# A change to a kernel

A Trainium2 kernel in Tile for eight cores. Each change is traced through the code before it is run; then its result is given, and at the end why.

## The reference

~~~python
import math
import jax, jax.numpy as jnp
from jax import lax
import numpy as np
D_MODEL = 1024
BATCH = 1
SEQ = 1024
DEPTH = 1
CHUNK = 64
Q_BLOCK = 128
HEAD_DIM = 64
DA_HEADS = 4
DA_VDIM = 2 * HEAD_DIM
DA_QK_WIDTH = DA_HEADS * 2 * HEAD_DIM
DA_WIDTH = DA_HEADS * DA_VDIM
SB_HEADS = 8
SB_WIDTH = SB_HEADS * HEAD_DIM
MIX_WIDTH = DA_WIDTH + SB_WIDTH
IN_WIDTH = 2 * DA_QK_WIDTH + DA_WIDTH + 3 * SB_WIDTH
ROPE_THETA = 500000.0
ROPE_DIM = HEAD_DIM // 4
PEER_HEADS = 8
PEER_QDIM = 256
PEER_HALF = PEER_QDIM // 2
N_KEYS = 128
N_EXPERTS = N_KEYS * N_KEYS
PEER_TOPK = 16
PEER_TOKEN_BLOCK = 128
EPS = 1e-6
kernel_name = "hybrid_diffattn_stickbreaking_peer"
def rmsnorm(x, g):
    xf = x.astype(jnp.float32)
    return xf * lax.rsqrt(jnp.mean(xf * xf, axis=-1, keepdims=True) + EPS) * g.astype(jnp.float32)
def rope_tables(seq):
    pos = jnp.arange(seq, dtype=jnp.float32)
    inv_freq = 1.0 / (ROPE_THETA ** (jnp.arange(0, ROPE_DIM, 2, dtype=jnp.float32) / ROPE_DIM))
    ang = pos[:, None] * inv_freq[None, :]
    return jnp.cos(ang), jnp.sin(ang)
def partial_rope(t, cos, sin):
    half = ROPE_DIM // 2
    t1 = t[..., :half]
    t2 = t[..., half:ROPE_DIM]
    return jnp.concatenate([t1 * cos - t2 * sin, t2 * cos + t1 * sin, t[..., ROPE_DIM:]], axis=-1)
def diff_attention(q, k, v, lam, sub_g, lambda_init):
    seq = q.shape[3]
    scale = HEAD_DIM ** -0.5
    outs = []
    for i in range(seq // Q_BLOCK):
        q0 = i * Q_BLOCK
        kend = q0 + Q_BLOCK
        s = jnp.einsum('bhcqd,bhckd->bhcqk', q[:, :, :, q0:kend], k[:, :, :, :kend]) * scale
        qpos = jnp.arange(q0, kend)
        kpos = jnp.arange(kend)
        mask = (kpos[None, :] // CHUNK) <= (qpos[:, None] // CHUNK)
        p = jax.nn.softmax(jnp.where(mask, s, -jnp.inf), axis=-1)
        w = p[:, :, 0] - lam * p[:, :, 1]
        outs.append(jnp.einsum('bhqk,bhkd->bhqd', w, v[:, :, :kend]))
    o = jnp.concatenate(outs, axis=2)
    return rmsnorm(o, sub_g) * (1.0 - lambda_init)
def stick_breaking_attention(q, k, v):
    seq = q.shape[2]
    scale = HEAD_DIM ** -0.5
    outs = []
    for i in range(seq // Q_BLOCK):
        q0 = i * Q_BLOCK
        kend = q0 + Q_BLOCK
        z = jnp.einsum('bhqd,bhkd->bhqk', q[:, :, q0:kend], k[:, :, :kend]) * scale
        qpos = jnp.arange(q0, kend)
        kpos = jnp.arange(kend)
        mask = kpos[None, :] < qpos[:, None]
        log_keep = jnp.where(mask, jax.nn.log_sigmoid(-z), 0.0)
        suffix = lax.cumsum(log_keep, axis=z.ndim - 1, reverse=True)
        log_a = jax.nn.log_sigmoid(z) + (suffix - log_keep)
        a = jnp.where(mask, jnp.exp(log_a), 0.0)
        outs.append(jnp.einsum('bhqk,bhkd->bhqd', a, v[:, :, :kend]))
    return jnp.concatenate(outs, axis=2)
def peer(xn, wq, keys, u, v):
    b, s, d = xn.shape
    t = b * s
    xt = xn.reshape(t, d)
    q = (xt @ wq.astype(jnp.float32)).reshape(t, PEER_HEADS, 2, PEER_HALF)
    sc = jnp.einsum('thcd,hcnd->thcn', q, keys.astype(jnp.float32))
    v1, i1 = lax.top_k(sc[:, :, 0], PEER_TOPK)
    v2, i2 = lax.top_k(sc[:, :, 1], PEER_TOPK)
    cand = (v1[..., :, None] + v2[..., None, :]).reshape(t, PEER_HEADS, PEER_TOPK * PEER_TOPK)
    best, ci = lax.top_k(cand, PEER_TOPK)
    e = (jnp.take_along_axis(i1, ci // PEER_TOPK, axis=-1) * N_KEYS
         + jnp.take_along_axis(i2, ci % PEER_TOPK, axis=-1))
    g = jax.nn.softmax(best, axis=-1)
    nb = t // PEER_TOKEN_BLOCK
    xb = xt.reshape(nb, PEER_TOKEN_BLOCK, d)
    eb = e.reshape(nb, PEER_TOKEN_BLOCK, PEER_HEADS * PEER_TOPK)
    gb = g.reshape(nb, PEER_TOKEN_BLOCK, PEER_HEADS * PEER_TOPK)
    def block(args):
        xx, ee, gg = args
        hid = jnp.einsum('td,tkd->tk', xx, u[ee].astype(jnp.float32))
        act = jax.nn.gelu(hid, approximate=False) * gg
        return jnp.einsum('tk,tkd->td', act, v[ee].astype(jnp.float32))
    out = lax.map(block, (xb, eb, gb))
    return out.reshape(b, s, d)
def setup_float32(seed: int = 0) -> dict:
    key = jax.random.key(0)
    ks = jax.random.split(key, 12)
    f32 = jnp.float32
    nrm = lambda k, shp, sc: jax.random.normal(k, shp, f32) * sc
    return {
        "x": nrm(ks[0], (BATCH, SEQ, D_MODEL), 1.0),
        "norm1_g": 1.0 + nrm(ks[1], (DEPTH, D_MODEL), 0.02),
        "w_in": nrm(ks[2], (DEPTH, D_MODEL, IN_WIDTH), D_MODEL ** -0.5),
        "da_qk_norm_g": 1.0 + nrm(ks[3], (DEPTH, 2, HEAD_DIM), 0.02),
        "da_lambda": nrm(ks[4], (DEPTH, 4, HEAD_DIM), 0.1),
        "da_subln_g": 1.0 + nrm(ks[5], (DEPTH, DA_VDIM), 0.02),
        "w_out": nrm(ks[6], (DEPTH, MIX_WIDTH, D_MODEL), MIX_WIDTH ** -0.5),
        "norm2_g": 1.0 + nrm(ks[7], (DEPTH, D_MODEL), 0.02),
        "peer_wq": nrm(ks[8], (DEPTH, D_MODEL, PEER_HEADS * PEER_QDIM), D_MODEL ** -0.5),
        "peer_keys": nrm(ks[9], (DEPTH, PEER_HEADS, 2, N_KEYS, PEER_HALF), PEER_HALF ** -0.5),
        "peer_u": nrm(ks[10], (DEPTH, N_EXPERTS, D_MODEL), D_MODEL ** -0.5),
        "peer_v": nrm(ks[11], (DEPTH, N_EXPERTS, D_MODEL), PEER_HEADS ** -0.5),
    }
def reference_float32(x, norm1_g, w_in, da_qk_norm_g, da_lambda, da_subln_g, w_out, norm2_g,
              peer_wq, peer_keys, peer_u, peer_v):
    b, s, _ = x.shape
    cos, sin = rope_tables(s)
    splits = [DA_QK_WIDTH, 2 * DA_QK_WIDTH, 2 * DA_QK_WIDTH + DA_WIDTH,
              2 * DA_QK_WIDTH + DA_WIDTH + SB_WIDTH, 2 * DA_QK_WIDTH + DA_WIDTH + 2 * SB_WIDTH]
    h_res = x.astype(jnp.float32)
    for l in range(DEPTH):
        lambda_init = 0.8 - 0.6 * math.exp(-0.3 * l)
        hn = rmsnorm(h_res, norm1_g[l])
        proj = hn @ w_in[l].astype(jnp.float32)
        qa, ka, va, qb, kb, vb = jnp.split(proj, splits, axis=-1)
        qa = qa.reshape(b, s, DA_HEADS, 2, HEAD_DIM).transpose(0, 2, 3, 1, 4)
        ka = ka.reshape(b, s, DA_HEADS, 2, HEAD_DIM).transpose(0, 2, 3, 1, 4)
        va = va.reshape(b, s, DA_HEADS, DA_VDIM).transpose(0, 2, 1, 3)
        qa = partial_rope(rmsnorm(qa, da_qk_norm_g[l, 0]), cos, sin)
        ka = partial_rope(rmsnorm(ka, da_qk_norm_g[l, 1]), cos, sin)
        lp = da_lambda[l].astype(jnp.float32)
        lam = jnp.exp(jnp.sum(lp[0] * lp[1])) - jnp.exp(jnp.sum(lp[2] * lp[3])) + lambda_init
        oa = diff_attention(qa, ka, va, lam, da_subln_g[l], lambda_init)
        qb = qb.reshape(b, s, SB_HEADS, HEAD_DIM).transpose(0, 2, 1, 3)
        kb = kb.reshape(b, s, SB_HEADS, HEAD_DIM).transpose(0, 2, 1, 3)
        vb = vb.reshape(b, s, SB_HEADS, HEAD_DIM).transpose(0, 2, 1, 3)
        ob = stick_breaking_attention(qb, kb, vb)
        mix = jnp.concatenate([oa.transpose(0, 2, 1, 3).reshape(b, s, DA_WIDTH),
                               ob.transpose(0, 2, 1, 3).reshape(b, s, SB_WIDTH)], axis=-1)
        h_res = h_res + mix @ w_out[l].astype(jnp.float32)
        h_res = h_res + peer(rmsnorm(h_res, norm2_g[l]), peer_wq[l], peer_keys[l], peer_u[l], peer_v[l])
    return h_res.astype(x.dtype)
_drawn_inputs = setup_float32
def setup_float32(seed=0):
    import zlib
    import numpy as np
    out = dict(_drawn_inputs(seed))
    spreads = {}
    factors = {'da_lambda': 126.824, 'da_subln_g': 2.898, 'norm2_g': 4.259}
    for name, (base, spread) in spreads.items():
        noise = np.random.default_rng([zlib.crc32(name.encode()), seed]).standard_normal(out[name].shape)
        drawn = base * np.exp(spread * noise) if base else spread * noise
        out[name] = __import__('jax').numpy.asarray(drawn.astype(out[name].dtype))
    for name, factor in factors.items():
        out[name] = (out[name] * factor).astype(out[name].dtype)
    return out
def setup_inputs():
    return {k: jnp.asarray(v).astype(jnp.bfloat16) for k, v in setup_float32(0).items()}
def reference(**inputs):
    out = reference_float32(**{k: v.astype(jnp.float32) for k, v in inputs.items()})
    return jax.tree.map(lambda v: v.astype(jnp.bfloat16), out)
~~~

## The kernel

This version passes the check below. Parts that the changes do not touch are left out, as marked.

~~~python
import math
from contextlib import ExitStack
import ml_dtypes
import numpy as np
from concourse import bass, mybir
from concourse.kernels.custom_comms.mesh import (
    tile_mesh_allgather_device,
    tile_mesh_alltoall_device,
    tile_mesh_reducescatter_device,
)
BF = mybir.dt.bfloat16
F32 = mybir.dt.float32
U32 = mybir.dt.uint32
I32 = mybir.dt.int32
AF = mybir.ActivationFunctionType
OP = mybir.AluOpType
AX = mybir.AxisListType
GROUPS = [list(range(8))]
EPS = 1e-6
NEG = -1e30
def input_shard_spec():
    ax = ("core_a", "core_b", "hbm")
    return {
        "peer_u": (None, ax, None),
        "peer_v": (None, ax, None),
    }
# ... lines 27 to 62 left out
def kernel(tc, ins, outs):
# ... lines 64 to 67 left out
    pu = ins["peer_u"][0]
    pv = ins["peer_v"][0]
    cdata, dmdata, csl, csdata, rowdata, offs = _consts()
    cdram = nc.inline_tensor(cdata, name="kconsts")
# ... lines 72 to 74 left out
    hdram = nc.dram_tensor("hres_scratch", [128, 1024], F32)
    ncc = cdata.shape[1]
    sy, sc, ve, te, gp = nc.sync, nc.scalar, nc.vector, nc.tensor, nc.gpsimd
    pid = nc.sync.partition_id()
    with ExitStack() as st:
        pers = st.enter_context(tc.sbuf_pool(name="pers", bufs=1))
        cst = pers.tile([128, ncc], BF, name="cst")
        def C(name, lo=0, hi=None):
            a, b = csl[name]
            return cst[:, a + lo : (b if hi is None else a + hi)]
        uT = pers.tile([128, 8, 2048], BF, name="uT")
        wq = pers.tile([128, 8, 2048], BF, name="wq", tag="wqv")
        keysT = pers.tile([128, 1, 2048], BF, name="keysT")
        xn2T = pers.tile([128, 8, 128], BF, name="xn2T")
        hres = pers.tile([128, 1024], F32, name="hres")
        small = pers.tile([128, 64], F32, name="small")
        irep = pers.tile([128, 128, 16], BF, name="irep")
        epsb = pers.tile([128, 1], F32, name="epsb")
        ve.memset(epsb[:], EPS)
        sc.preload_act_table_set("natural_log_exp_and_others")
        with tc.sbuf_pool(name="att", bufs=1) as att, tc.sbuf_pool(name="att2", bufs=2) as att2, tc.psum_pool(name="psa", bufs=2) as psp:
            def ps2(dt=F32, n=1024):
                return psp.tile([128, n], dt, name="ps", tag="ps")
            def ps1(dt=F32, n=512):
                return psp.tile([128, n], dt, name="po", tag="po", bufs=4)
            def ps1b():
                return psp.tile([128, 512], F32, name="pa", tag="ps")
            def pst():
                return psp.tile([128, 512], BF, name="pt", tag="ps")
            g1 = att.tile([128, 8], BF, name="g1")
            gqk = att.tile([128, 1], BF, name="gqk")
            wS = att.tile([128, 8, 448], BF, name="wS")
            xT = pers.tile([128, 8, 1024], BF, name="xT", tag="xa")
            lpt = att.tile([128, 256], BF, name="lpt")
            subg = att.tile([128, 128], BF, name="subg")
            g2row = att.tile([128, 1024], BF, name="g2row")
            onesd = att.tile([128, 128], BF, name="onesd")
            wrm = att.tile([128, 512], BF, name="wrm")
            csT = att.tile([128, 2, 1024], F32, name="csT", tag="t_cs")
            xown = att.tile([128, 1024], BF, name="xown")
            wo = att.tile([128, 8, 1024], BF, name="wo")
            a2rs = att.tile([128, 8, 64], BF, name="a2rs")
            a2rd = att.tile([128, 8, 128], BF, name="a2rd")
            ve.memset(onesd[:], 1.0 / 1024)
            ve.memset(wrm[:], 0.0)
            qa = att.tile([128, 1024], BF, name="qa")
            ka = att.tile([128, 1024], BF, name="ka")
# ... lines 122 to 136 left out
            def load_w(o, n, s):
                sy.dma_start(
                    out=wS[:, :, o : o + n],
                    in_=w_in[:, bass.ds(s, n)].rearrange("(c p) n -> p c n", p=128),
                )
            for t in range(2):
                for o, n, s in cols[2 - 2 * t : 4 - 2 * t]:
                    load_w(o, n, s)
                sy.dma_start_transpose(out=xT[:, :, t * 512 : t * 512 + 512], in_=x[t * 512 : t * 512 + 512, :])
            sy.dma_start(out=cst[:], in_=cdram[:, :])
            for o, n, s in cols[4:]:
                load_w(o, n, s)
            for o in (0, 64):
                sy.dma_start(out=csT[o : o + 16], in_=csdram[:, :, :])
            sy.dma_start(out=qa[65:73, :], in_=dmdram[0, 1:9, :])
            sy.dma_start(out=ka[64:73, :], in_=dmdram[1, :, :])
            sy.dma_start(out=lpt[:], in_=ins["da_lambda"][0].rearrange("a d -> (a d)").partition_broadcast(128))
            sy.dma_start(out=subg[:], in_=ins["da_subln_g"][0].partition_broadcast(128))
            sy.dma_start(out=g2row[:], in_=ins["norm2_g"][0].partition_broadcast(128))
            sy.dma_start_transpose(out=keysT[:], in_=ins["peer_keys"][0].rearrange("h c n d -> (h c n) d"))
            for eb in range(3):
                sy.dma_start_transpose(out=uT[:, :, eb * 512 : eb * 512 + 512], in_=pu[eb * 512 : eb * 512 + 512, :])
            sy.dma_start(out=wo[:], in_=ins["w_out"][0].rearrange("(c p) n -> p c n", p=128))
            sy.dma_start(out=xown[:], in_=x[bass.ds(pid * 128, 128), :])
            wqv = ins["peer_wq"][0].rearrange("(c p) n -> p c n", p=128)
            sy.dma_start(out=wq[:, :, 0:1024], in_=wqv[:, :, 0:1024])
            def warm(n):
                pw = ps1()
                for k in range(n):
                    ins_ = te.matmul(pw[:], lhsT=wrm[:, 0:128], rhs=wrm[:], start=True, stop=True)
                    tc.keep_in_program_order(ins_)
            warm(24)
            g1f = att.tile([128, 8], F32, name="g1f")
            def fold(eng, lo, hi, cs):
                for c in cs:
                    if eng is sc:
                        sc.activation(wS[:, c, lo:hi], wS[:, c, lo:hi], AF.Copy, scale=g1f[:, c : c + 1])
                    else:
                        eng.tensor_scalar(out=wS[:, c, lo:hi], in0=wS[:, c, lo:hi], scalar1=g1f[:, c : c + 1], scalar2=None, op0=OP.mult)
            def chunks(lo):
                r = []
                while lo < 1024:
                    hi = min(1024, (lo // 512 + 1) * 512)
                    r.append((lo, hi))
                    lo = hi
                return r
            def mm(o, l, r, start, stop):
                te.matmul(o, lhsT=l, rhs=r, start=start, stop=stop, skip_group_check=True)
            rbc = att.tile([128, 1024], F32, name="rbc", tag="t_rbc")
            rT = att.tile([128, 8], F32, name="rT")
            qkb = att.tile([128, 2, 1024], BF, name="qkb", tag="t_x")
            gqf = att.tile([128, 1], F32, name="gqf")
            rotg = att.tile([128, 128], BF, name="rotg")
            vAB = att.tile([128, 8, 196], BF, name="vAB")
            a2ss = att.tile([128, 8, 64], BF, name="a2ss")
            a2sd = att.tile([128, 8, 128], BF, name="a2sd")
            qb2 = att.tile([128, 1024], BF, name="qb2", tag="t_racc")
            qb3 = att.tile([128, 1024], BF, name="qb3")
            nmb = att.tile([128, 8], BF, name="nmb")
            rz = att.tile([128, 8], F32, name="rz")
            toff = [sum(1024 - 128 * bb for bb in range(b)) for b in range(8)]
            tri_n = toff[7] + 128
            def tv(t, b, lo, hi):
                return t[:, toff[b] + lo - b * 128 : toff[b] + hi - b * 128]
            spT = att.tile([128, tri_n], BF, name="spT")
            nm2 = att.tile([128, 4, 2], F32, name="nm2")
# ... lines 203 to 206 left out
            gp.memset(qb3[0:64], 0.0)
            gp.memset(vAB[:, :, 192:193], 1.0)
            half = [slice(0, 512), slice(512, 1024)]
            def squares(hf, engs):
                sq = []
                for c2 in range(4):
                    q = att2.tile([128, 2, 512], BF, name=f"sq{c2 % 2}")
                    xs = xT[:, 2 * c2 : 2 * c2 + 2, half[hf]]
                    if engs[c2] is sc:
                        sc.activation(q[:], xs, AF.Square)
                    else:
                        engs[c2].tensor_mul(out=q[:], in0=xs, in1=xs)
                    sq.append(q)
                return sq
            def stats(hf, sq, ks=(0, 1)):
                pss = ps1()
                for k in ks:
                    ve.tensor_add(out=sq[2 * k][:], in0=sq[2 * k][:], in1=sq[2 * k + 1][:])
                    for c in range(2):
                        te.matmul(pss[:], lhsT=onesd[:], rhs=sq[2 * k][:, c, :], start=k == ks[0] and c == 0, stop=k == ks[1] and c == 1)
                return pss
            def stats_out(hf, pss):
                lnr = att2.tile([128, 512], F32, name="lnr")
                sc.activation(lnr[:], pss[:], AF.Ln, bias=epsb[:])
                sc.activation(rbc[:, half[hf]], lnr[:], AF.Exp, scale=-0.5)
            def project(hf, o, pa):
                for c in range(8):
                    te.matmul(pa[:, 0:512], lhsT=wS[:, c, o * 128 : o * 128 + 128], rhs=xT[:, c, half[hf]], start=c == 0, stop=c == 7)
            def scale_rows(hf, pa, *prev):
                prev = prev or None
                ts = half[hf]
                qkr = att2.tile([128, 512], F32, name="qkr")
                ve.tensor_mul(out=qkr[:], in0=pa[:, 0:512], in1=rbc[:, ts])
                qnb = att2.tile([128, 512], BF, name="qnb", tag="sqn")
                sc.copy(qnb[:], qkr[:])
                sqq = att2.tile([128, 512], BF, name="sqq", tag="sqn")
                sc.activation(sqq[:], qkr[:], AF.Square)
                t1 = att2.tile([128, 512], F32, name="t1")
                if prev is not None:
                    rope_add(prev[0], prev[1])
                    k_out(0, prev[0], prev[2])
# ... lines 248 to 250 left out
            def sb_rows(hf, pa):
                ts = half[hf]
                ve.scalar_tensor_tensor(out=qkb[64:128, 0, ts], in0=pa[0:64, 0:512], scalar=0.125, in1=rbc[0:64, ts], op0=OP.mult, op1=OP.mult)
                ve.tensor_mul(out=qkb[64:128, 1, ts], in0=pa[64:128, 0:512], in1=rbc[64:128, ts])
            def head_mm(qnb, sqq):
                pr, pq = ps1(), ps1()
                te.matmul(pr[:], lhsT=rotg[:], rhs=qnb[:], start=True, stop=True)
                te.matmul(pq[:], lhsT=C("bones"), rhs=sqq[:], start=True, stop=True)
                return pr, pq
            def head_rn(pq):
                rn = att2.tile([128, 512], F32, name="rn", tag="lnr")
                sc.activation(rn[:], pq[:], AF.Ln, bias=epsb[:])
                sc.activation(rn[:], rn[:], AF.Exp, scale=-0.5)
                return rn
            def rope_sin(hf, pr):
                t2 = att2.tile([128, 512], F32, name="t2", bufs=1)
                ve.tensor_mul(out=t2[:], in0=pr[:], in1=csT[:, 1, half[hf]])
                return t2
            def rope_add(t1, t2):
                ve.tensor_add(out=t1[:], in0=t1[:], in1=t2[:])
            def token_stats(sq):
                pr_ = ps1()
                for i in range(4):
                    for k in range(2):
                        for c in range(2):
                            mm(pr_[:, i : i + 1], sq[2 * k][:, c, i * 128 : i * 128 + 128], onesd[:, 0:1], k == 0 and c == 0, k == 1 and c == 1)
                return pr_
            def token_rms(hf, pr_):
                r4 = rT[:, hf * 4 : hf * 4 + 4]
                sc.activation(r4, pr_[:, 0:4], AF.Ln, bias=epsb[:])
                sc.activation(r4, r4, AF.Exp, scale=-0.5)
            def q_out(hf, t1, rn):
                ve.tensor_mul(out=qa[0:64, half[hf]], in0=t1[0:64], in1=rn[0:64])
            def k_out(hf, t1, rn):
                gp.tensor_mul(out=ka[0:64, half[hf]], in0=t1[64:128], in1=rn[64:128])
            units = [(6, 7), (4, 5), (3,), (2,), (1,), (0,)]
            def span(u):
                if u == (6, 7):
                    return ps2(), {6: -768, 7: -640}, 0
                if u == (4, 5):
                    return ps2(), {4: -512, 5: -128}, 0
                return ps2(), {u[0]: 0}, u[0] * 128
            def unit_out(t, u, p, p0):
                n = sum(1024 - b * 128 for b in u)
                return t[:, toff[u[0]] : toff[u[0]] + n], p[:, p0 : p0 + n]
            def softplus(u):
                pz, z0, p0 = span(u)
                for b in u:
                    for lo, hi in chunks(b * 128):
                        dg = lo == b * 128
                        o = z0[b]
                        mm(pz[:, lo + o : hi + o], kb[:, b * 128 : b * 128 + 128], qb[:, lo:hi], True, not dg)
                        if dg:
                            mm(pz[:, lo + o : lo + o + 128], C("ident"), C("msb"), False, True)
                dst, src = unit_out(spT, u, pz, p0)
                sc.activation(dst, src, AF.Softplus)
            def rowmax(i):
                kend = i * 128 + 128
                for hf_, (lo, hi) in enumerate(((0, min(512, kend)), (512, kend))):
                    if hi <= lo:
                        continue
                    pS = ps1()
                    mm(pS[:, 0 : hi - lo], qa[:, i * 128 : i * 128 + 128], ka[:, lo:hi], True, True)
                    dst = nmb[:, i : i + 1] if i < 4 else nm2[:, i - 4, hf_ : hf_ + 1]
                    ve.tensor_reduce(out=dst, in_=pS[:, 0 : hi - lo], axis=AX.X, op=OP.max, negate=True)
            def maxrow(hf):
                if hf:
                    ve.tensor_tensor(out=nmb[:, 4:8], in0=nm2[:, :, 0], in1=nm2[:, :, 1], op=OP.min)
                pm = ps1()
                for i in range(4):
                    mm(pm[64:65, i * 128 : i * 128 + 128], nmb[:, hf * 4 + i : hf * 4 + i + 1], C("ident"), True, True)
                ve.tensor_copy(qa[64:65, half[hf]], pm[64:65, :])
            vps = {}
            def values(b):
                if b % 2 == 0:
                    vps[b // 2] = ps1()
                o = (b % 2) * 192
                for c in range(8):
                    mm(vps[b // 2][:, o : o + 192], xT[:, c, b * 128 : b * 128 + 128], wS[:, c, 256:448], c == 0, c == 7)
            def values_out(j):
                for b in (2 * j, 2 * j + 1):
                    o = (b % 2) * 192
                    sc.activation(vAB[:, b, 0:192], vps[j][:, o : o + 192], AF.Copy, scale=rT[:, b : b + 1])
            def key_fold(b, eng):
                lo, n = (b + 1) * 128, 896 - b * 128
                f = att2.tile([64, 1024], BF, name="fold", tag="qkr")
                eng.tensor_add(out=f[:, 0:n], in0=tv(spT, b + 1, lo, 1024)[0:64], in1=tv(spT, b + 1, lo, 1024)[64:128])
                return f
            def key_sum(b, f):
                lo, n = (b + 1) * 128, 896 - b * 128
                qx, qo = (qb3, qb2) if b % 2 else (qb2, qb3)
                ve.tensor_add(out=qx[0:64, lo:], in0=qo[0:64, lo:], in1=f[:, 0:n])
            def sb_weights(u):
                pz, z0, p0 = span(u)
                for b in reversed(u):
                    qx = qb if b == 7 else (qb3 if b % 2 else qb2)
                    o = z0[b]
                    for lo, hi in chunks(b * 128):
                        dg = lo == b * 128
                        mm(pz[:, lo + o : hi + o], kb[:, b * 128 : b * 128 + 128], qx[:, lo:hi], True, False)
                        if dg:
                            mm(pz[:, lo + o : lo + o + 128], C("ident"), C("msb"), False, False)
                        mm(pz[:, lo + o : hi + o], C("negtri"), tv(spT, b, lo, hi), False, True)
                dst, src = unit_out(aT, u, pz, p0)
                sc.activation(dst, src, AF.Exp)
            def da_exp(u):
                if u in ((0,), (1,), (2,)):
                    b = u[0]
                    for lo, hi in chunks(b * 128):
                        pS = ps1()
                        mm(pS[:, 0 : hi - lo], ka[:, b * 128 : b * 128 + 128], qa[:, lo:hi], True, True)
                        sc.activation(tv(pT, b, lo, hi), pS[:, 0 : hi - lo], AF.Exp, scale=0.125)
                    return
                pS, z0, p0 = span(u)
                for b in u:
                    o = z0[b]
                    for lo, hi in chunks(b * 128):
                        mm(pS[:, lo + o : hi + o], ka[:, b * 128 : b * 128 + 128], qa[:, lo:hi], True, True)
                dst, src = unit_out(pT, u, pS, p0)
                sc.activation(dst, src, AF.Exp, scale=0.125)
            MS = mybir.EngineType
            cx = ExitStack()
            cc = cx.enter_context(tc.collective(replica_groups=GROUPS, shared_outs=[a2rs[:], a2rd[:]], sems=2))
            with tc.manual_schedule(engines={MS.Activation, MS.DVE, MS.Pool, MS.PE}):
# ... lines 375 to 384 left out
                project(0, 1, pa01)
                pa10 = ps1()
                project(1, 0, pa10)
                token_rms(0, pt0)
                sq = squares(1, (ve, gp, ve, sc))
                ve.tensor_scalar(out=rotg[:], in0=C("rot"), scalar1=gqf[:], scalar2=None, op0=OP.mult)
                fold(gp, 256, 448, range(2))
                qnb, sqq, t10 = scale_rows(0, pa00)
# ... lines 393 to 433 left out
                for b in (6, 5):
                    key_sum(b, key_fold(b, ve))
                f4 = key_fold(4, ve)
                rowmax(4)
                maxrow(0)
                softplus(units[5])
                rowmax(5)
                sc.preload_act_table_set("natural_log_exp_and_others")
                aT = att.tile([128, tri_n], BF, name="aT")
                rowmax(6)
                sb_weights(units[0])
                key_sum(4, f4)
                f3 = key_fold(3, ve)
                rowmax(7)
                values(6)
                values(7)
                values_out(3)
                sb_weights(units[1])
                maxrow(1)
                key_sum(3, f3)
                f2 = key_fold(2, ve)
                sb_weights(units[2])
                key_sum(2, f2)
                f1 = key_fold(1, ve)
                pT = pers.tile([128, tri_n], BF, name="pT", tag="xa")
                da_exp((0,))
                sb_weights(units[3])
                key_sum(1, f1)
                f0 = key_fold(0, ve)
                da_exp((1,))
                sb_weights(units[4])
                key_sum(0, f0)
                sb_weights(units[5])
                da_exp((2,))
                lpr = att.tile([128, 128], F32, name="lpr")
                lv = lpt[:].rearrange("p (a b d) -> p a b d", a=2, b=2)
                ve.tensor_mul(out=lpr[:].rearrange("p (a d) -> p a d", a=2), in0=lv[:, :, 0, :], in1=lv[:, :, 1, :])
                ls = small[:, 0:2]
                ve.reduce_sum(out=ls, in_=lpr[:].rearrange("p (a d) -> p a d", a=2), axis=AX.X)
                le = small[:, 2:4]
                sc.activation(le, ls, AF.Exp)
                neglam = small[:, 4:5]
                ve.tensor_tensor(out=neglam, in0=le[:, 1:2], in1=le[:, 0:1], op=OP.subtract)
                ve.tensor_scalar(out=neglam, in0=neglam, scalar1=-0.2, scalar2=None, op0=OP.add)
                ve.tensor_scalar(out=subg[:], in0=subg[:], scalar1=0.8, scalar2=None, op0=OP.mult)
                po = None
                def da_out(i):
                    nonlocal po
                    if i % 3 == 0:
                        po = ps1()
                    o = (i % 3) * 129
                    for b in range(i + 1):
                        mm(po[:, o : o + 129], tv(pT, b, i * 128, i * 128 + 128), vAB[:, b, 64:193], b == 0, b == i)
                    if i % 3 == 2 or i == 7:
                        i0, i1 = i - i % 3, i + 1
                        pv3 = po[:, 0:387].rearrange("p (i f) -> p i f", i=3)[:, 0 : i1 - i0, :]
                        ve.reciprocal(rz[:, i0:i1], pv3[:, :, 128])
                        ve.tensor_tensor(out=a2sd[:, i0:i1, :], in0=pv3[:, :, 0:128], in1=rz[:, i0:i1].unsqueeze(2).to_broadcast([128, i1 - i0, 128]), op=OP.mult)
                pvs = psp.tile([128, 8, 64], F32, name="pv", tag="po", bufs=4)
                for i in range(8):
                    for b in range(i + 1):
                        mm(pvs[:, i, :], tv(aT, b, i * 128, i * 128 + 128), vAB[:, b, 0:64], b == 0, b == i)
                ve.tensor_copy(a2ss[:], pvs[:])
                inc = cc.remote_dma_broadcast_einops(a2rs[:], a2ss[:], remote_sem=cc.sems[0], rearrange="R P S F -> S P R F")
                cc.wait_inc(cc.sems[0], inc, acquire=[a2rs[:]])
                da_out(0)
                da_exp((3,))
                da_out(1)
                da_exp((4, 5))
                da_out(2)
                da_out(3)
                da_exp((6, 7))
                for i in range(4, 8):
                    da_out(i)
            inc = cc.remote_dma_broadcast_einops(a2rd[:], a2sd[:], remote_sem=cc.sems[1], rearrange="R P S F -> S P R F")
            cc.wait_inc(cc.sems[1], inc, acquire=[a2rd[:]])
            cx.close()
            xnall = pers.tile([128, 8, 8, 128], BF, name="xnall", tag="xa")
            xnf = xnall[:].rearrange("p r c t -> p r (c t)")
            cx = ExitStack()
            cc = cx.enter_context(tc.collective(replica_groups=GROUPS, shared_outs=[xnf], sems=1, stream="ag"))
            mixT = att.tile([128, 8, 128], BF, name="mixT")
            ph = [ps1(), ps1()]
            for d in range(2):
                mm(ph[d][:], C("ident"), xown[:, d * 512 : d * 512 + 512], True, False)
            pt = pst()
            mixb = att.tile([128, 512], BF, name="mixb")
# ... lines 521 to 524 left out
            for d in range(2):
                for c in range(4, 8):
                    mm(ph[d][:], mixT[:, c, :], wo[:, c, d * 512 : d * 512 + 512], False, False)
            warm(5)
            oa = att.tile([128, 4, 128], F32, name="oa", tag="t_oa")
# ... lines 530 to 532 left out
            oasq = att.tile([128, 4, 128], F32, name="oasq", tag="t_racc")
# ... lines 534 to 536 left out
            for h in range(3):
                sc.activation(oasq[:, h, :], oa[:, h, :], AF.Square, accum_out=ms[:, h : h + 1])
                if h == 0:
                    tc.keep_in_program_order(sc.dma_start(out=wq[:, :, 1024:2048], in_=wqv[:, :, 1024:2048]))
            sc.activation(ms, ms, AF.Ln, scale=1.0 / 128, bias=epsb[:])
            sc.activation(ms, ms, AF.Exp, scale=-0.5)
            mix = att.tile([128, 512], BF, name="mix")
            ve.tensor_tensor(out=oa[:], in0=oa[:], in1=subg[:].unsqueeze(1).to_broadcast([128, 4, 128]), op=OP.mult)
            for g in range(2):
                pt = pst()
                for h in (g, g + 2):
                    hs = slice(h * 128, h * 128 + 128)
                    if g == 0:
                        ve.tensor_scalar(out=mix[:, hs], in0=oa[:, h, :], scalar1=ms[:, h : h + 1], scalar2=None, op0=OP.mult)
                    else:
                        sc.activation(mix[:, hs], oa[:, h, :], AF.Copy, scale=ms[:, h : h + 1])
# ... lines 553 to 559 left out
            hsq = att.tile([128, 1024], BF, name="hsq", tag="t_rbc")
            hg = att.tile([128, 1024], F32, name="hg", tag="t_cs")
            ss = small[:, 12:15]
            for d in range(2):
                sl = slice(d * 512, d * 512 + 512)
                for c in (0, 2, 1, 3):
                    mm(ph[d][:], mixT[:, c, :], wo[:, c, sl], False, c == 3)
                sc.activation(hsq[:, sl], ph[d][:], AF.Square, accum_out=ss[:, d : d + 1])
                if d == 0:
# ... lines 569 to 574 left out
            xn = att.tile([128, 1024], BF, name="xn", tag="t_x")
            for c0, c1 in ((0, 5), (5, 8)):
                sl = slice(c0 * 128, c1 * 128)
                pt = psp.tile([128, 640], BF, name="pt", tag="ps")
                if c0 == 0:
                    ve.tensor_scalar(out=xn[:, sl], in0=hg[:, sl], scalar1=rs, scalar2=None, op0=OP.mult)
                else:
                    sc.activation(xn[:, sl], hg[:, sl], AF.Copy, scale=rs)
# ... lines 583 to 585 left out
                if c0 == 0:
                    tc.keep_in_program_order(ve.tensor_copy(hres[:, 0:512], ph[0][:]))
                    tc.keep_in_program_order(ve.tensor_copy(dst, pt[:, 0 : (c1 - c0) * 128]))
                else:
                    tc.keep_in_program_order(sc.copy(hres[:, 512:1024], ph[1][:]))
                    tc.keep_in_program_order(sc.copy(dst, pt[:, 0 : (c1 - c0) * 128]))
        pb = st.enter_context(tc.sbuf_pool(name="peer", bufs=1))
        psp = st.enter_context(tc.psum_pool(name="psb", bufs=2))
        def psq(dt=F32, n=512):
            return psp.tile([128, n], dt, name="ps", tag="ps", bufs=4)
        def psu():
            return psp.tile([128, 1024], F32, name="pu", tag="pu")
        hid = pb.tile([128, 16, 1024], BF, name="hid")
        idxT = pb.tile([128, 3, 128], BF, name="idxT")
        hq = pb.tile([128, 8, 128], F32, name="hq")
# ... lines 601 to 603 left out
        with tc.sbuf_pool(name="rt", bufs=1) as rt:
            cdec = rt.tile([128, 4096], BF, name="cdec")
# ... lines 606 to 608 left out
            qT = rt.tile([128, 2, 16, 128], BF, name="qT")
            scs = rt.tile([128, 16, 128], F32, name="scs")
            def scores(grp):
                pk = psq()
                for j in range(4):
                    bl = grp * 4 + j
                    for lv_ in range(2):
                        mm(pk[:, j * 128 : j * 128 + 128], qT[:, lv_, bl, :], keysT[:, 0, bl * 128 : bl * 128 + 128], lv_ == 0, lv_ == 1)
                sc.copy(scs[:, grp * 4 : grp * 4 + 4, :].rearrange("p a t -> p (a t)"), pk[:])
            for grp in range(4):
                pq = psq()
                for j in range(4):
                    for c in range(8):
                        bl = grp * 4 + j
                        mm(pq[:, j * 128 : j * 128 + 128], wq[:, c, bl * 128 : bl * 128 + 128], xn2T[:, c, :], c == 0, c == 7)
                qh = qT[:, 0, grp * 4 : grp * 4 + 4, :].rearrange("p a t -> p (a t)")
                sc.copy(qh, pq[:])
                ve.tensor_tensor(out=qT[:, 1, grp * 4 : grp * 4 + 4, :].rearrange("p a t -> p (a t)"), in0=pq[:], in1=qh, op=OP.subtract)
                if grp:
                    scores(grp - 1)
                if grp == 2:
                    tc.keep_in_program_order(sc.dma_start(out=hdram[:, :], in_=hres[:]))
                    tc.keep_in_program_order(sc.dma_start(out=irep[:].rearrange("p a b -> p (a b)"), in_=rowdram[:].partition_broadcast(128)))
            scores(3)
            vS = pers.tile([128, 16, 1024], BF, name="vS", tag="wqv")
            sy.dma_start(out=vS[:], in_=pv.rearrange("(b p) d -> p b d", p=128))
            sy.dma_start_transpose(out=uT[:, :, 1536:2048], in_=pu[1536:2048, :])
            vals = rt.tile([128, 16, 16], F32, name="vals")
            idx = rt.tile([128, 16, 16], U32, name="idx")
            for bl in range(16):
                s = scs[:, bl, :]
                ve.max(out=vals[:, bl, 0:8], in_=s)
                ve.max_index(out=idx[:, bl, 0:8], in_max=vals[:, bl, 0:8], in_values=s)
                ve.match_replace(out=s, in_to_replace=vals[:, bl, 0:8], in_values=s, imm_value=-3e38)
                ve.max(out=vals[:, bl, 8:16], in_=s)
                ve.max_index(out=idx[:, bl, 8:16], in_max=vals[:, bl, 8:16], in_values=s)
            vv = vals[:].rearrange("p (h c) k -> p h c k", c=2)
            v1, v2 = vv[:, :, 0, :], vv[:, :, 1, :]
            cand = rt.tile([128, 8, 96], F32, name="cand")
# ... lines 648 to 658 left out
            idf = rt.tile([128, 16, 16], BF, name="idf")
            gp.tensor_copy(idf[:], idx[:])
            iv = idf[:].rearrange("p (h c) k -> p h c k", c=2)
            di = rt.tile([128, 8, 16], BF, name="di")
            gp.tensor_copy(di[:, :, 0:1], iv[:, :, 0, 0:1])
            gp.tensor_tensor(out=di[:, :, 1:16], in0=iv[:, :, 0, 1:16], in1=iv[:, :, 0, 0:15], op=OP.subtract)
            rep = rt.tile([128, 2, 16, 128], BF, name="rep")
# ... lines 666 to 668 left out
            best = rt.tile([128, 8, 16], F32, name="best")
            ci = rt.tile([128, 8, 16], U32, name="ci")
# ... lines 671 to 677 left out
            gx = rt.tile([128, 8, 16], F32, name="gx")
            ve.tensor_tensor(out=gx[:], in0=best[:], in1=best[:, :, 0:1].to_broadcast([128, 8, 16]), op=OP.subtract)
            sc.activation(gx[:].rearrange("p h k -> p (h k)"), gx[:].rearrange("p h k -> p (h k)"), AF.Exp)
            lst = rt.tile([128, 3, 128], BF, name="lst")
            cb = rt.tile([128, 128], BF, name="cb")
            cif = ci[:].rearrange("p h k -> p (h k)")
            ve.tensor_copy(cb[:], cif)
            w1 = rt.tile([128, 128], F32, name="w1")
            w2 = rt.tile([128, 128], F32, name="w2")
            ve.tensor_scalar(out=w1[:], in0=cb[:], scalar1=48.0, scalar2=4.0, op0=OP.is_lt, op1=OP.mult)
            ve.tensor_scalar(out=w2[:], in0=cb[:], scalar1=32.0, scalar2=8.0, op0=OP.is_lt, op1=OP.mult)
            wi = rt.tile([128, 128], U32, name="wi")
            ve.scalar_tensor_tensor(out=wi[:], in0=w1[:], scalar=3.0, in1=w2[:], op0=OP.add, op1=OP.add)
            ve.tensor_tensor(out=wi[:], in0=wi[:], in1=cif, op=OP.bitwise_and)
            bb = rt.tile([128, 128], BF, name="bb")
            ve.tensor_copy(bb[:], wi[:])
            for side in range(2):
                src = cb if side == 0 else bb
                mk = rt.tile([128, 16, 128], BF, name="mk", tag="mk")
# ... lines 697 to 703 left out
                m2 = rt.tile([128, 8, 128], BF, name="m2", tag="m2")
                ve.tensor_add(out=m2[:], in0=mk[:, 0::2, :], in1=mk[:, 1::2, :])
                m3 = rt.tile([128, 4, 128], BF, name="m3", tag="m3")
                ve.tensor_add(out=m3[:], in0=m2[:, 0::2, :], in1=m2[:, 1::2, :])
                m4 = rt.tile([128, 2, 128], BF, name="m4", tag="m4")
# ... lines 709 to 717 left out
            ve.tensor_copy(idxT[:].rearrange("p a t -> p (a t)"), pl[:, 0:384])
        gt = st.enter_context(tc.sbuf_pool(name="gt", bufs=2))
        hq7 = gt.tile([16, 1, 1024], F32, name="hq7", tag="hq7", bufs=1)
        def gates(q):
            gsend = gt.tile([128, 128, 32], BF, name="gsend")
            grecv = gt.tile([128, 8, 512], BF, name="grecv", bufs=4)
            for g in range(2):
                t0 = q * 32 + g * 16
                def col(a):
                    return idxT[:, a, t0 : t0 + 16].unsqueeze(1).to_broadcast([128, 128, 16])
                o1 = gt.tile([128, 128, 16], BF, name="o1")
                o2 = gt.tile([128, 128, 16], BF, name="o2")
# ... lines 730 to 732 left out
                for t4 in range(4):
                    pg = psq()
                    for tt in range(4):
                        mm(pg[:, tt * 128 : tt * 128 + 128], o2[:, :, t4 * 4 + tt], o1[:, :, t4 * 4 + tt], True, True)
                    sc.copy(gsend[:, :, g * 16 + t4 * 4 : g * 16 + t4 * 4 + 4], pg[:].rearrange("p (t i) -> p i t", t=4))
            tile_mesh_alltoall_device(tc, grecv[:], gsend[:].rearrange("p (s i) t -> p s (i t)", s=8), replica_groups=GROUPS, stream="gates")
            return grecv
        def apply(q, grecv):
            for i4 in range(4):
                sl = slice(i4 * 4, i4 * 4 + 4)
                for g in range(2):
                    gv = grecv[:].rearrange("p r (i g t) -> p g i r t", i=16, g=2)[:, g]
                    lo = (2 * q + g) * 128
                    hv = hid[:, :, lo : lo + 128].rearrange("p i (r t) -> p i r t", r=8)
                    ve.tensor_mul(out=hv[:, sl], in0=hv[:, sl], in1=gv[:, sl])
        grecvs = [gates(q) for q in range(4)]
        for eb in range(16):
            pu_ = psu()
            for th in range(2):
                for c in range(8):
                    te.matmul(pu_[:, th * 512 : th * 512 + 512], lhsT=uT[:, c, eb * 128 : eb * 128 + 128], rhs=xnall[:, th * 4 : th * 4 + 4, c, :], start=c == 0, stop=c == 7)
            sc.activation(hid[:, eb, :].rearrange("p (q r t) -> p r q t", q=8, r=8), pu_[:].rearrange("p (r q t) -> p r q t", r=8, q=8), AF.Gelu)
            if eb == 0:
                tc.keep_in_program_order(sc.dma_start(out=hq7[:], in_=hdram[112:128, :].unsqueeze(1)))
                tc.keep_in_program_order(sc.dma_start(out=hq[:], in_=hdram[:, :].rearrange("(q t) (a f) -> (t a) q f", q=8, a=8)))
        for q in range(4):
            apply(q, grecvs[q])
        io = pers.tile([128, 16384], BF, name="io", tag="uT")
        parts = io[:, 0:8192]
        evs = io[:, 8192:16384]
        ov = out[0].rearrange("(r q t) (a f) -> q (t a) r f", r=8, q=8, a=8)
        with tc.manual_schedule(engines={mybir.EngineType.Pool}):
            for g0, ng in [(g, 1) for g in range(7)]:
                part = parts[:, g0 * 1024 : (g0 + ng) * 1024].rearrange("p (a g f) -> p a g f", a=8, g=ng)
                for g in range(ng):
                    po = [psq(), psq()]
                    order = [(eb, d) for eb in range(16) for d in range(2)]
                    for eb, d in order:
                        l = hid[:, eb, (g0 + g) * 128 : (g0 + g) * 128 + 128]
                        mm(po[d][:], l, vS[:, eb, d * 512 : d * 512 + 512], eb == 0, eb == 15)
                    for d in range(2):
                        pv2 = po[d][:].rearrange("p (a f) -> p a f", a=4)
                        dst = part[:, 4 * d : 4 * d + 4, g, :]
                        if d == 0:
# ... lines 777 to 780 left out
                red = gt.tile([128, 256], BF, name="red")
                tile_mesh_reducescatter_device(tc, red[:, 0:n], part.rearrange("p a g f -> p (a g f)"), "R (S t) (a e) -> S (t a) e", sizes={"t": 16, "a": 8}, replica_groups=GROUPS)
                fo = gt.tile([128, 256], BF, name="fo")
# ... lines 784 to 786 left out
                for g in range(ng):
                    sy.dma_start(out=ov[g0 + g], in_=ev[:, :, g * 128 : g * 128 + 128])
        MT = mybir.EngineType
        with tc.manual_schedule(engines={MT.Activation, MT.DVE, MT.Pool, MT.PE}):
            part = parts[:, 7168:8192].unsqueeze(1)
            ev = evs[:, 7168:8192].unsqueeze(1)
            tl = gt.tile([128, 1, 1024], BF, name="tl", tag="grecv", bufs=4)
            fo = gt.tile([16, 1, 1024], BF, name="fo7", tag="grecv", bufs=4)
            oh = out[0].rearrange("(r q t) f -> q r t f", r=8, q=8)
            pieces = [(0, 0, 512), (0, 512, 768), (0, 768, 1024)]
            def piece(t, k):
                g, lo, hi = pieces[k]
                return t[:, g, lo:hi]
            dst = [piece(tl, k) for k in range(3)] + [piece(ev, k) for k in range(3)]
            with tc.collective(replica_groups=GROUPS, shared_outs=dst, sems=6, stream="tail") as cc:
                def compute(k):
                    g, lo, hi = pieces[k]
                    t0 = (7 + g) * 128
                    for c0 in range(lo, hi, 512):
                        c1 = min(hi, c0 + 512)
                        pp = psp.tile([128, 512], F32, name="pl7", tag="pu")
                        for eb in range(16):
                            mm(pp[:, 0 : c1 - c0], hid[:, eb, t0 : t0 + 128], vS[:, eb, c0:c1], eb == 0, eb == 15)
                        sc.copy(part[:, g, c0:c1], pp[:, 0 : c1 - c0])
                    inc = cc.remote_dma_broadcast_einops(piece(tl, k), piece(part, k), remote_sem=cc.sems[k], rearrange="R (S t) f -> S (R t) f")
                    cc.wait_inc(cc.sems[k], inc, acquire=[piece(tl, k)])
                def collect(k):
                    g, lo, hi = pieces[k]
                    for c0 in range(lo, hi, 512):
                        c1 = min(hi, c0 + 512)
                        pc = psq()
                        mm(pc[0:16, 0 : c1 - c0], C("sel"), tl[:, g, c0:c1], True, True)
                        ve.tensor_add(out=fo[:, g, c0:c1], in0=pc[0:16, 0 : c1 - c0], in1=hq7[:, g, c0:c1])
                    inc = cc.remote_dma_broadcast_einops(piece(ev, k), piece(fo, k), remote_sem=cc.sems[3 + k], repeat="R t f -> S (R t) f")
                    cc.wait_inc(cc.sems[3 + k], inc, acquire=[piece(ev, k)])
# ... lines 822 to 827 left out
            for k in range(3):
                g, lo, hi = pieces[k]
                tc.keep_in_program_order(sy.dma_start(out=oh[7 + g][:, :, lo:hi], in_=piece(ev, k)))
~~~

## The check

Each version is built for the chip and then run in the instruction-level simulator with its race detector on. The run must end, and the outputs must be finite and agree with the reference within bounds. A version can fail by a data race, a semaphore race, a deadlock, NaN or inf, wrong values, a read of memory that it has not written, or a refusal by the build. The simulator fills memory that was never written with NaN and refuses most reads of bytes that still belong to an earlier tile. Tile gives a tile its slot at its first write; tiles of one tag take their slots in the order in which the code first writes them, while other ready work may be reordered; a deadlock over slots is found when the kernel is built.

## Change 1, to the kernel above

~~~diff
--- before.py
+++ after.py
@@ -354,7 +354,7 @@
                 dst, src = unit_out(aT, u, pz, p0)
                 sc.activation(dst, src, AF.Exp)
             def da_exp(u):
-                if u in ((0,), (1,), (2,)):
+                if u in ((0,), (1,)):
                     b = u[0]
                     for lo, hi in chunks(b * 128):
                         pS = ps1()
@@ -449,8 +449,8 @@
                 values(7)
                 values_out(3)
                 sb_weights(units[1])
+                key_sum(3, f3)
                 maxrow(1)
-                key_sum(3, f3)
                 f2 = key_fold(2, ve)
                 sb_weights(units[2])
                 key_sum(2, f2)
@@ -476,35 +476,30 @@
                 ve.tensor_tensor(out=neglam, in0=le[:, 1:2], in1=le[:, 0:1], op=OP.subtract)
                 ve.tensor_scalar(out=neglam, in0=neglam, scalar1=-0.2, scalar2=None, op0=OP.add)
                 ve.tensor_scalar(out=subg[:], in0=subg[:], scalar1=0.8, scalar2=None, op0=OP.mult)
-                po = None
-                def da_out(i):
-                    nonlocal po
-                    if i % 3 == 0:
-                        po = ps1()
-                    o = (i % 3) * 129
-                    for b in range(i + 1):
-                        mm(po[:, o : o + 129], tv(pT, b, i * 128, i * 128 + 128), vAB[:, b, 64:193], b == 0, b == i)
-                    if i % 3 == 2 or i == 7:
-                        i0, i1 = i - i % 3, i + 1
-                        pv3 = po[:, 0:387].rearrange("p (i f) -> p i f", i=3)[:, 0 : i1 - i0, :]
+                pgs = [ps1(), ps1(), ps1()]
+                pvs = psp.tile([128, 8, 64], F32, name="pv", tag="po", bufs=4)
+                def da_out(b):
+                    for i in range(b, 8):
+                        o = (i % 3) * 129
+                        mm(pgs[i // 3][:, o : o + 129], tv(pT, b, i * 128, i * 128 + 128), vAB[:, b, 64:193], b == 0, b == i)
+                    if b % 3 == 2 or b == 7:
+                        i0, i1 = b - b % 3, b + 1
+                        pv3 = pgs[b // 3][:, 0:387].rearrange("p (i f) -> p i f", i=3)[:, 0 : i1 - i0, :]
                         ve.reciprocal(rz[:, i0:i1], pv3[:, :, 128])
                         ve.tensor_tensor(out=a2sd[:, i0:i1, :], in0=pv3[:, :, 0:128], in1=rz[:, i0:i1].unsqueeze(2).to_broadcast([128, i1 - i0, 128]), op=OP.mult)
-                pvs = psp.tile([128, 8, 64], F32, name="pv", tag="po", bufs=4)
+                da_out(0)
+                da_out(1)
+                da_exp((3,))
+                da_exp((4, 5))
                 for i in range(8):
                     for b in range(i + 1):
                         mm(pvs[:, i, :], tv(aT, b, i * 128, i * 128 + 128), vAB[:, b, 0:64], b == 0, b == i)
                 ve.tensor_copy(a2ss[:], pvs[:])
                 inc = cc.remote_dma_broadcast_einops(a2rs[:], a2ss[:], remote_sem=cc.sems[0], rearrange="R P S F -> S P R F")
                 cc.wait_inc(cc.sems[0], inc, acquire=[a2rs[:]])
-                da_out(0)
-                da_exp((3,))
-                da_out(1)
-                da_exp((4, 5))
-                da_out(2)
-                da_out(3)
                 da_exp((6, 7))
-                for i in range(4, 8):
-                    da_out(i)
+                for b in range(2, 8):
+                    da_out(b)
             inc = cc.remote_dma_broadcast_einops(a2rd[:], a2sd[:], remote_sem=cc.sems[1], rearrange="R P S F -> S P R F")
             cc.wait_inc(cc.sems[1], inc, acquire=[a2rd[:]])
             cx.close()
@@ -632,7 +627,6 @@
             scores(3)
             vS = pers.tile([128, 16, 1024], BF, name="vS", tag="wqv")
             sy.dma_start(out=vS[:], in_=pv.rearrange("(b p) d -> p b d", p=128))
-            sy.dma_start_transpose(out=uT[:, :, 1536:2048], in_=pu[1536:2048, :])
             vals = rt.tile([128, 16, 16], F32, name="vals")
             idx = rt.tile([128, 16, 16], U32, name="idx")
             for bl in range(16):
@@ -753,6 +747,7 @@
                     te.matmul(pu_[:, th * 512 : th * 512 + 512], lhsT=uT[:, c, eb * 128 : eb * 128 + 128], rhs=xnall[:, th * 4 : th * 4 + 4, c, :], start=c == 0, stop=c == 7)
             sc.activation(hid[:, eb, :].rearrange("p (q r t) -> p r q t", q=8, r=8), pu_[:].rearrange("p (r q t) -> p r q t", r=8, q=8), AF.Gelu)
             if eb == 0:
+                tc.keep_in_program_order(sc.dma_start_transpose(out=uT[:, :, 1536:2048], in_=pu[1536:2048, :]))
                 tc.keep_in_program_order(sc.dma_start(out=hq7[:], in_=hdram[112:128, :].unsqueeze(1)))
                 tc.keep_in_program_order(sc.dma_start(out=hq[:], in_=hdram[:, :].rearrange("(q t) (a f) -> (t a) q f", q=8, a=8)))
         for q in range(4):
~~~

### Trace

**Step 1. The diff, hunk by hunk.**
- `da_exp`: `(2,)` leaves the per-chunk branch; it now goes through `span`, so PSUM tag `ps` instead of `po`, and one `Exp` into `pT`.
- `key_sum(3, f3)` moves ahead of `maxrow(1)`: `qb3`, `f3`, `nmb`, `qa` row 64, one `po` tile.
- `da_out` is rewritten from one query block at a time to one key block at a time: `pgs` holds three `po` tiles, with groups of 129 columns; `pvs` is named earlier; the `pvs` matmuls and first broadcast move after `da_exp((4, 5))`.
- The transpose into `uT[:, :, 1536:2048]` leaves the sync queue, ahead of routing, and goes to the scalar queue at `eb == 0`.

**Step 2. `da_exp((2,))` through `span`.** Does the wide form address the right columns? `span((2,))` returns `ps2()`, `{2: 0}`, `p0 = 256`. `chunks(256)` gives (256, 512) and (512, 1024). The matmuls write `pS[:, 256:512]` and `pS[:, 512:1024]`, each inside one 512-column fp32 bank. `unit_out` takes n = 1024 - 256 = 768, so it reads `p[:, 256:1024]` and writes `pT` from `toff[2] = 1024 + 896 = 1920` for 768 columns. That is the range `tv(pT, 2, ...)` addresses. Every byte read was written by the two matmuls.

**Step 3. `key_sum(3)` before `maxrow(1)`.** Does any value cross between them? `key_sum(3)` has b odd, so it reads `qb2` and `f3` and writes `qb3[0:64, 512:]`. `maxrow(1)` reads `nm2` and `nmb` and writes `nmb[:, 4:8]` and `qa[64:65, 512:1024]`. The sets are disjoint. The last earlier reader of `qb3`, key block 5 in `sb_weights(units[1])`, still precedes the write in the code, and Tile tracks that write-after-read. The swap only changes the vector order.

**Step 4. Slots of tag `po`.** Can three long-lived tiles and `pvs` starve another allocation? The tag has 4 buffers. `da_out(0)` runs i = 0..7, so it first-writes `pgs[0]`, then `pgs[1]` at i = 3, then `pgs[2]` at i = 6. `pvs` is first written later and takes the fourth slot. Until the block ends, the remaining calls are `da_exp((3,))`, `((4, 5))` and `((6, 7))`, which all use `ps2()`, tag `ps`. Earlier `po` tiles from `da_exp((0,))` and `((1,))` are read by `Exp` instructions that come before. The next `po` tiles are `ph`, after the `pgs` reads. No cycle of slots appears.

**Step 5. Data available to each `da_out(b)`.** `da_out(0)` and `da_out(1)` need `pT` blocks 0 and 1, written by `da_exp((0,))` and `((1,))`. `da_out(2)` needs block 2 from the earlier `da_exp((2,))`; blocks 3 to 7 are exponentiated before `for b in range(2, 8)`. `vAB[:, b, 64:193]` comes from `values_out` and `gp.memset(vAB[:, :, 192:193], 1.0)`. All operands are written in time.

**Step 6. Accumulation inside one bank of `pgs`.** Each tile is `[128, 512]` fp32, exactly 2 KiB, one bank. Query blocks 0, 1, 2 occupy columns 0:129, 129:258, 258:387 of `pgs[0]`, all 128 partitions. The flags are `b == 0` for start and `b == i` for stop. Do the groups stay independent?

The Trainium skill's page "PSUM — Partial Sum Buffer" states that a starting matmul clears the written-bits of the whole 2 KiB bank on the quadrants it writes, and that a later non-starting matmul overwrites where the bit is clear. By hand for `pgs[0]`:
- b = 0, i = 0: start; bits set on 0:129; the group is complete.
- b = 0, i = 1: start; bank bits cleared, then set on 129:258.
- b = 0, i = 2: start; bank bits cleared again, then set on 258:387 only. Data in 129:258 stays, its bits are clear.
- b = 1, i = 1: start is False; bits on 129:258 are clear, so the product overwrites the b = 0 partial.
- b = 1, i = 2: bits are set, so it adds.
- b = 2, i = 2: adds.

Query block 1 therefore ends with key block 1 alone. Block 0 is intact because its data is not cleared and nothing writes it again.

**Step 7. The other two banks.** `pgs[1]` holds i = 3, 4, 5. At b = 0 all three start in order, leaving bits only for i = 5. At b = 1, i = 3 and i = 4 overwrite; i = 5 adds. From b = 2 on all bits are set and everything adds. Blocks 3 and 4 lose key block 0. `pgs[2]` holds i = 6, 7: the start of i = 7 clears the bits of i = 6, which loses key block 0 at b = 1. In sum, query blocks 1, 3, 4 and 6 lack their first 128 keys. The TensorE order is fixed by program order here, since `MS.PE` is under `manual_schedule`, so no schedule avoids it. `mm` passes `skip_group_check=True`, so the group check is switched off.

Does the replaced code escape the same rule? There, query block i ran all its b before the next block started in that bank, so each group was finished when its bits were cleared. The remaining `pvs` loop, with b inside i, still has that form.

**Step 8. What the lost block does to numbers.** Column 128 of each group, the ones column, is the softmax denominator, and it loses the same block. `ve.reciprocal(rz[:, i0:i1], pv3[:, :, 128])` still sees the diagonal block's positive exponentials, where each token attends itself, so no zero divisor follows for normalised q and k of 64 dimensions. The result is a softmax over the wrong set of keys: for tokens 128 to 255 half the keys or more vanish. `subg` scales a normalised difference of these outputs, so the error is not shrunk, and it reaches `w_out`, the residual and expert choice. The values are finite and far off.

**Step 9. Bank sharing between PE and DVE.** At b = 2 DVE reads `pgs[0]`; later PE writes for b = 3 start at i = 3, in `pgs[1]`. At b = 5 it reads `pgs[1]` and PE goes on in `pgs[2]`. Tile orders same-bank pairs within a tile, so this closes.

**Step 10. The moved transpose.** Who reads `uT[:, :, 1536:2048]` first? The matmul at eb = 12 (12 * 128 = 1536), after the write at `eb == 0` in the code. Later `io` reuses tag `uT` and follows those reads. The scalar queue is HWDGE, where the skill's DMA page places plain transposes; dtype is bf16 and the destination is SBUF. The exchange from `gates` may still be in flight; Tile serialises transposes against collectives and remote sends. The left-out lines of `gates` do not change the first reader.

**Step 11. Weighing.** Slots, operands, the moved transpose and the vector swap all close. The interleaved starting groups of steps 6 and 7 lose a partial sum on every schedule, without an error raised by the chip. The forecast is a run that ends with finite outputs that disagree with the reference.

Verdict before the run: it gives wrong values (chance of passing: 3 in 100).

### Result

The version gave wrong values.

~~~text
AssertionError: relative error 5.220495e-01 > 2e-2
assert 0.5220495073985456 < 0.02
~~~

## Trying a fix

Steps 6 and 7 found this fault: relative error 5.220495e-01 against 2e-2 fits the lost key block 0 of query blocks 1, 3, 4 and 6. A repair must clear each bank of `pgs` once, at its first matmul, keeping the key-block order.

~~~diff
--- before.py
+++ after.py
@@ -482,5 +482,5 @@
                     for i in range(b, 8):
                         o = (i % 3) * 129
-                        mm(pgs[i // 3][:, o : o + 129], tv(pT, b, i * 128, i * 128 + 128), vAB[:, b, 64:193], b == 0, b == i)
+                        mm(pgs[i // 3][:, o : o + 129], tv(pT, b, i * 128, i * 128 + 128), vAB[:, b, 64:193], b == 0 and i % 3 == 0, b == i)
                     if b % 3 == 2 or b == 7:
                         i0, i1 = b - b % 3, b + 1
~~~

Each bank's only start is now at i = 0, 3 or 6 with b = 0. The other groups' first matmuls find clear bits on disjoint columns and overwrite; all later ones add. No tile or slot is added, and PE order is fixed by `manual_schedule`. The remaining risk is a second numerical fault behind the first, such as the moved transpose, which the trace found ordered. A pass is likely. Chance of passing: 93 in 100.

The patched version passed the check.

The run confirms that starting once per bank restores the sums; it was not on a chip. The patch cures the fault, adds no order and gives up nothing of the change, whose other hunks passed together, none tested alone. "A repair must clear each bank" is too strong: on trn2, zeroing `pgs` on VectorE before its matmuls, with no start on any, would do too.

## Why change 1 failed

The deciding rule is on the Trainium skill's page "PSUM — Partial Sum Buffer": a starting matmul clears the written-bits of the whole bank on the quadrants it writes, not the data. The old `da_out(i)` could start every group safely because each one finished before the next start in its bank. A chip would be harmed too: the page reports wrong numbers without an error.

The trace in hindsight. The forecast was right, by the real cause: steps 6 and 7 decided it, and their list of blocks 1, 3, 4 and 6 recounts correctly.

Step 8 holds in its count too: "for tokens 128 to 255 half the keys or more vanish". By the mask's chunks of 64, tokens 192 to 255 lose 128 of 256 keys, exactly half, and tokens 128 to 191 lose 128 of 192. Its remark that the error reaches expert choice follows from the code, but no run measured it separately.

The doubts closed in steps 2 to 5, 9 and 10 concern lines that the patched version keeps, and it passed the simulator with them.

To carry over. When a loop exchange leaves several matmul accumulation groups open in one PSUM bank, replay the start flags in issue order for each quadrant and check that no start falls between the first and the last matmul of another group there. For groups on disjoint columns, one start, on the first matmul issued there, is enough.
